# A change to a kernel

A Trainium2 kernel in raw Bass. Each change is traced through the code before it is run; then its result is given, and at the end why.

## The inputs

From the reference program:

~~~python
D_MODEL = 1024
BATCH = 1
SEQ = 512
DEPTH = 2
N_A = DEPTH // 2
N_B = DEPTH - N_A
PLE_DIM = 256
N_HEADS = 16
HEAD_DIM = 64
ROPE_DIM = 32
QK_DIM = HEAD_DIM + ROPE_DIM
Q_LORA = 384
KV_LORA = 256
MIX_WIDTH = N_HEADS * HEAD_DIM
MLA_IN = Q_LORA + KV_LORA + ROPE_DIM + MIX_WIDTH
SB_IN = 2 * MIX_WIDTH
ROPE_THETA = 10000.0
Q_BLOCK = 128
EPS = 1e-6
N_A_LAYERS = DEPTH // 2
N_B_LAYERS = DEPTH - N_A_LAYERS
CHUNK = 128
A_EXPAND = 2
A_WIDTH = A_EXPAND * D_MODEL
A_GROUPS = 16
A_GROUP_DIM = A_WIDTH // A_GROUPS
N_Q_HEADS = D_MODEL // HEAD_DIM
N_KV_HEADS = max(1, N_Q_HEADS // 8)
Q_PER_KV = N_Q_HEADS // N_KV_HEADS
B_WIDTH = N_Q_HEADS * HEAD_DIM
KV_WIDTH = N_KV_HEADS * HEAD_DIM
WINDOW = 128
EPS_2 = 1e-5
_drawn_inputs = setup_inputs
def setup_inputs(seed=0):
    out = dict(first_inputs(seed))
    for name, value in second_inputs(seed + 1).items():
        if name != "x":
            out[name + "_2"] = value
    return out
def setup_inputs(seed=0):
    import zlib
    import numpy as np
    out = dict(_drawn_inputs(seed))
    spreads = {}
    factors = {'mla_ln_g': 8.0,
     'mla_q_norm_g': 8.0,
     'mla_kv_norm_g': 8.0,
     'mla_q_head_g': 8.0,
     'mla_k_head_g': 8.0,
     'kv_ln_g': 8.0,
     'sb_ln_g': 8.0,
     'a_norm_g_2': 8.0,
     'a_ln_g_2': 31.36,
     'a_ln_b_2': 28.855,
     'a_bs_2': 8.0,
     'kv_norm_g_2': 23.258,
     'b_kv_2': 19.404,
     'b_norm_g_2': 21.512,
     'b_bq_2': 8.0,
     'b_sinks_2': 182.264,
     'final_norm_g_2': 20.359}
    for name, (base, spread) in spreads.items():
        noise = np.random.default_rng([zlib.crc32(name.encode()), seed]).standard_normal(out[name].shape)
        drawn = base * np.exp(spread * noise) if base else spread * noise
        out[name] = __import__('jax').numpy.asarray(drawn.astype(out[name].dtype))
    for name, factor in factors.items():
        out[name] = (out[name] * factor).astype(out[name].dtype)
    return out
~~~

## The kernel

This version passes the check below. Parts that the changes do not touch are left out, as marked.

~~~python
import numpy as np
from contextlib import ExitStack
import concourse.bass as bass
from concourse import mybir
F32 = mybir.dt.float32
F32R = mybir.dt.float32r
I32 = mybir.dt.int32
ALU = mybir.AluOpType
ACT = mybir.ActivationFunctionType
AX = mybir.AxisListType
P = 128
T = 512
# ... lines 13 to 15 left out
HEADS = 16
PAIRS = HEADS // 2
HD = 64
# ... lines 19 to 33 left out
def constants():
# ... lines 35 to 37 left out
    inv_swa = (np.float32(10000.0) ** (-np.arange(0, HD, 2, dtype=np.float32) / np.float32(HD))).astype(np.float32)
    ang = (np.arange(T, dtype=np.float32)[:, None] * inv_swa[None, :]).astype(np.float32)
    cos, sin = np.cos(ang), np.sin(ang)
    cos2 = np.concatenate([cos, cos], 1).reshape(MB, P, HD).transpose(1, 0, 2).reshape(P, MB * HD)
    sin2 = np.concatenate([-sin, sin], 1).reshape(MB, P, HD).transpose(1, 0, 2).reshape(P, MB * HD)
# ... lines 43 to 65 left out
class Chain:
# ... lines 67 to 78 left out
    def end(self, count):
        assert self.n - self.n0 == self.per, (self.n - self.n0, self.per)
        self.n, self.off = self.n0 + self.per * count, 0
# ... lines 82 to 85 left out
def build(nc, ctx, ins, out, cols):
    sems = {}
    def S(name):
        if name not in sems:
            sems[name] = ctx.enter_context(nc.semaphore(name))
        return sems[name]
# ... lines 92 to 107 left out
    SGM = at[0]
# ... lines 109 to 114 left out
    ident, keep_t, inv_mla = (cst[:, slice(*cols[n])] for n in ("ident", "keep_t", "inv_mla"))
# ... lines 116 to 130 left out
    def put(name, shape, kb, dt=F32, of=None):
        off = (R2 if of is None else of) + int(kb * 1024)
        assert of is not None or off + int(np.prod(shape[1:])) * 4 <= nc.sbuf_usable_end, name
        return nc.alloc_sbuf_tensor_at(name, shape, dt, offset=off)
# ... lines 135 to 139 left out
    p_tok = put("p_tok", [P, MB, PLE], 0, of=SGM)
# ... lines 141 to 143 left out
    q_tok = put("q_tok", [P, MB, HEADS * QK], 20)
    kv_tok = put("kv_tok", [P, MB, HEADS, 2 * HD], 44)
# ... lines 146 to 149 left out
    sq_tok = put("sq_tok", [P, MB, 4 * QK], 4, of=SGM)
    qT = [put(f"qT{s}", [P, T], 10 + 2 * s) for s in range(2)]
    kT = [put(f"kT{s}", [P, T], 14 + 2 * s) for s in range(2)]
    v_pair = put("v_pair", [P, MB, P], 18)
    q_ring = [put(f"q_ring{s}", [P, MB, QK], 76 + 1.5 * s) for s in range(2)]
    k_ring = [put(f"k_ring{s}", [P, MB, QK], 79 + 1.5 * s) for s in range(2)]
    rope = put("rope", [P, 5, MB, ROPE], 82)
    head_g = put("head_g", [P, 2, QK], 76)
    rope_b = [put(f"rope_b{s}", [P, MB, ROPE], 84.5 + 0.5 * s) for s in range(2)]
# ... lines 159 to 168 stand in the diff
    a_T = [put("a_T0", [P, TRI], 80), put("a_T1", [P, TRI], 4, of=SGM)]
    v_g = put("v_g", [P, GROUPS, MB, P], 0)
    ug = put("ug", [P, GROUPS, T], 32)
    wsT = put("wsT", [P, GROUPS, P], 64)
    ws_tok = put("ws_tok", [P, GROUPS, P], 72)
    bs_all = put("bs_all", [P, GROUPS, P], 72)
    v_ring = [put(f"v_ring{s}", [P, MB, P], 80 + 2 * s) for s in range(2)] + [put(f"v_ring{2 + s}", [P, MB, P], 2 * s, of=SGM) for s in range(2)]
    ln_g, ln_b = put("ln_g", [P, GW], 0, of=SG), put("ln_b", [P, GW], 8, of=SG)
# ... lines 177 to 179 left out
    k_dup = put("k_dup", [P, MB, 2, 2 * HD], 4)
# ... lines 181 to 187 left out
    bkv_all, bq_all = put("bkv_all", [P, KVW], 82), put("bq_all", [P, D], 0, of=SGM)
    cos2, sin2 = put("cos2", [P, MB, HD], 83), put("sin2", [P, MB, HD], 84)
    sink = put("sink", [P, HEADS], 85)
# ... lines 191 to 203 left out
    q_ss, k_ss = little(HEADS, MB), little(HEADS, MB)
# ... lines 205 to 210 left out
    minus_half = little(HEADS * MB)
# ... lines 212 to 239 left out
    LINEARS = [
        Linear("mla_cq", w_in, 8, columns(0, 672, 336), True, A0, items("h_mla")),
        Linear("mla_gate", w_in, 8, columns(672, 1696), False, A0, items("h_mla")),
        Linear("q_up", ins["mla_w_q_up"][0], 3, columns(0, HEADS * QK, 4 * QK), True, CQ[:3], IQ),
# ... lines 244 to 250 left out
        Linear("sb_q", w_sb, 8, columns(0, D), False, A1, items("h_sb")),
# ... lines 252 to 260 left out
        Linear("b_gate", w_b, 8, columns(D, 2 * D), False, A0, items("h_bq")),
# ... lines 262 to 267 left out
    group_read = []
    for L in LINEARS:
        lin[L.name] = L
        L.load0, L.group0 = len(loads), n_groups
        L.read, L.read0 = read_by.get(L.name, (L.name + "_read", 0))
        for g, (c0, w) in enumerate(L.groups):
            group_read.append((L.read, L.read0 + 4 * (g + 1)))
# ... lines 275 to 282 left out
    def end_load(name):
        return lin[name].load0 + lin[name].lpg * lin[name].n
# ... lines 285 to 287 left out
    def gain(name, k=0, rows=P):
        c = GAIN[name] + k
        return gains[0:rows, c:c + 1]
# ... lines 291 to 296 left out
    W_SCORES, W_PROBS, W_OUT, W_Q = (4, 6), 0, 2, 3
# ... lines 298 to 326 left out
    def _(pe):
# ... lines 328 to 331 left out
        def group(L, g, i=None, before={}):
            G = L.group0 + g
            for l, last in ((0, "o_read"), (1, "o2_read")):
                if G == lin[f"out{l}"].group0 + 1:
                    pe.wait_ge(S(last), HEADS)
# ... lines 337 to 339 left out
            if G == lin["b_out"].group0 + 1:
                pe.wait_ge(S("ow_read"), HEADS)
            if G == lin["g_g"].group0 + 1:
                pe.wait_ge(S("sv_read"), 4 + GROUPS)
            if G in norm_bank:
                pe.wait_ge(S("rstd_ok"), norm_bank[G])
            banks = ps[4 * (G % 2):4 * (G % 2) + 4]
            if G >= 2:
                pe.wait_ge(S(group_read[G - 2][0]), group_read[G - 2][1] + (0 if i is None else 8 * i))
# ... lines 349 to 356 left out
            for k in range(L.kt):
                r = L.load0 + g * L.lpg + k // 2
                if k % 2 == 0:
                    pe.wait_ge(S("lo_ready"), (r + 1) + (0 if i is None else 2 * L.lpg * i))
# ... lines 361 to 371 left out
                if k % 2 == 1 or k == L.kt - 1:
                    mm.then_inc(S("ring_used"), 1)
        def linear(name, r=None, before={}, late={}):
            L = lin[name]
            if name in LOOPED:
                with pe.Fori(0, L.n // 2) as i:
                    for g in range(2):
                        group(L, g, i)
            else:
                for g in range(L.n):
                    group(L, g, before=late if g == L.n - 1 else {} if g else before if r is None else norm(r, L.group0))
# ... lines 383 to 388 left out
        def norm(r, G):
            bank = ps[4 * ((G + 1) % 2) + 3]
            def sums():
                if r:
                    pe.wait_ge(S(group_read[G - 1][0]), group_read[G - 1][1])
# ... lines 394 to 414 left out
        def latents(first, last):
            def do():
                G = lin["q_up"].group0
                pe.wait_ge(S(group_read[G - 2][0]), group_read[G - 2][1])
                for k in range(first, last):
# ... lines 420 to 428 left out
        def to_T(s, ring, sem, bank=7):
# ... lines 430 to 439 left out
        def mla_scores(h, s, first):
# ... lines 441 to 443 left out
            for j in reversed(range(MB)):
                b, c = QRY_BANK[j]
                n = (j + 1) * P
                pe.matmul(ps[b][:, c:c + n], qT[s][0:QK, j * P:(j + 1) * P], kT[s][0:QK, 0:n],
                          start=j != 0, stop=False, skip_group_check=True)
                pe.matmul(ps[b][:, c + j * P:c + n], ident_r[:, :], causal_r[:, :], start=False, stop=True, skip_group_check=True)\
                    .then_inc(S("s_done"), 1)
        def mla_probs_T(h, first):
# ... lines 452 to 454 left out
            for n, q in enumerate(reversed(range(MB))):
# ... lines 456 to 461 left out
        def mla_values(h, pair, first):
            pe.wait_ge(S("pT_a"), h + 1)
            pe.wait_ge(S("pT_b"), h + 1)
            pe.wait_ge(S("v_ok"), pair + 1)
            if not first:
                pe.wait_ge(S("o_read"), h)
            for j in range(MB):
                t = pe.matmul(ps[6][:, j * P:T], v_pair[:, j, :], prT[:, KEY_COL[j]:KEY_COL[j] + T - j * P],
                              start=j == 0, stop=j == MB - 1, skip_group_check=True)
            t.then_inc(S("o_done"), 1)
        def mla_pair(i, first=False, last=False):
            a, b = 2 * i, 2 * i + 1
            mla_scores(a, 0, first)
            if first:
                pe.wait_ge(S(group_read[G + 3][0]), group_read[G + 3][1])
# ... lines 477 to 482 left out
            if not last:
                mla_q(a + 2, 0)
            mla_values(a, i, first)
            if not last:
                mla_k(a + 2, 0)
            mla_probs_T(b, False)
        G = lin["kv_up"].group0
        assert G % 2 == 0
        def first_head():
            pe.wait_ge(S(group_read[G + 2][0]), group_read[G + 2][1])
# ... lines 493 to 497 left out
        mla_pair(0, first=True)
        with pe.Fori(1, PAIRS - 1) as i:
            mla_pair(i)
        mla_pair(PAIRS - 1, last=True)
        def on_the_way(l):
# ... lines 503 to 509 left out
            def spatial_weights():
                pe.wait_ge(S("o2_read"), HEADS)
# ... lines 512 to 517 left out
            if l:
                return {2: extra_inputs, 6: spatial_weights}
            return {1: lambda: mla_values(HEADS - 1, PAIRS - 1, False), 2: extra_inputs}
        pe.wait_ge(S("pT_a"), HEADS)
        linear("out0", before=on_the_way(0))
        linear("proj0")
        linear("gate0")
# ... lines 525 to 540 stand in the diff
        def sb_tails(h, s):
            for j in reversed(range(MB)):
                b, c = KEY_BANK[j]
                if j in (0, MB - 1):
                    pe.wait_ge(S("sp_done"), 2 * h + (1 if j else 2))
                for k in range(j, MB):
                    n = T - k * P
                    to = ps[3 * s + b][:, c + (k - j) * P:c + (k - j) * P + n]
                    w = neg_tri_r if k == j else neg_one_r
                    pe.matmul(to, w[:, :], sp_h[:, KEY_COL[k]:KEY_COL[k] + n], start=False, stop=False, skip_group_check=True)
                    t = pe.matmul(to, w[:, :], sp_l[:, KEY_COL[k]:KEY_COL[k] + n], start=False, stop=k == MB - 1, skip_group_check=True)
            t.then_inc(S("tail_done"), 1)
        def sb_values(h, s, pair):
            pe.wait_ge(S("a_done"), h + 1)
            pe.wait_ge(S("v2_ok"), pair + 1)
            if not (isinstance(h, int) and h < 2):
                pe.wait_ge(S("o2_read"), h - 1)
            for j in range(MB):
                t = pe.matmul(ps[6 + s][:, j * P:T], v_pair2[:, j, :], a_T[s][:, KEY_COL[j]:KEY_COL[j] + T - j * P],
                              start=j == 0, stop=j == MB - 1, skip_group_check=True)
            t.then_inc(S("o2_done"), 1)
        def sb_step(h, s, pair, scores=True):
            sb_tails(h, s)
# ... lines 564 to 590 stand in the diff
        for s in range(2):
            sb_step(HEADS - 2 + s, s, PAIRS - 1, scores=False)
        sb_values(HEADS - 1, 1, PAIRS - 1)
        linear("out1", before=on_the_way(1))
        linear("proj1")
        linear("gate1")
        linear("g_v", 2)
        linear("g_u")
        assert lin["g_g"].group0 % 2 == 0
        with pe.Fori(0, GROUPS // 4) as i:
            for s in range(4):
# ... lines 602 to 605 left out
                for c in range(MB):
                    t = pe.matmul(ps[4 + s][:, c * P:(c + 1) * P], v_ring[s][:, c, :], wsT[:, bass.ds(g, 1), :],
                                  start=c == 0, stop=c == MB - 1, skip_group_check=True)
# ... lines 609 to 613 left out
        G = lin["b_gate"].group0
        assert G % 2 == 1
        def keys_and_q():
            pe.wait_ge(S(group_read[G][0]), group_read[G][1])
# ... lines 618 to 622 left out
            win_q(0, W_SCORES[0] + 1)
# ... lines 624 to 627 left out
        def win_scores(h, s, e):
            rows = slice(HD * s, HD * s + HD)
            for n in range(MB):
                bank, c = ps[W_SCORES[s] + n // 2], (n % 2) * 256
                q = bqT[rows, n * P:(n + 1) * P]
                if n == 0:
                    pe.matmul(bank[:, P:2 * P], q, k2T[rows, e, 0:P], start=True, stop=False, skip_group_check=True)
                    pe.matmul(bank[:, P:2 * P], ident_r[:, :], window_r[:, P:2 * P], start=False, stop=True, skip_group_check=True)
                else:
                    pe.matmul(bank[:, c:c + 256], q, k2T[rows, e, (n - 1) * P:(n + 1) * P], start=n == 2, stop=False, skip_group_check=True)
                    t = pe.matmul(bank[:, c:c + 256], ident_r[:, :], window_r[:, :], start=False, stop=True, skip_group_check=True)
            t.then_inc(S("w_done"), 1)
        def win_probs_T(s):
            for j in range(MB):
                bank, c = ps[W_PROBS + j // 2], (j % 2) * 256
# ... lines 643 to 646 left out
        def win_values(h, s, e, first=False):
# ... lines 648 to 650 left out
            for j in range(MB):
                n = min(256, T - j * P)
                t = pe.matmul(ps[W_OUT][:, j * P:j * P + n], v_dup[:, e, j, :], pwT[s][:, j, 0:n],
                              start=j == 0, stop=j == MB - 1, skip_group_check=True)
            t.then_inc(S("ow_done"), 1)
        def win_q(i, bank=W_Q):
            pe.wait_ge(S("bq_ok"), i + 1)
            if not (isinstance(i, int) and i == 0):
                pe.wait_ge(S("bqT_ok"), i)
            for m in range(MB):
                t = pe.transpose(ps[bank][:, m * P:(m + 1) * P], bqr[:, m, :], ident)
            t.then_inc(S("bqT_done"), 1)
        def win_step(h, s, i, before, after, q=True):
            if after is not None:
                if s == 0:
                    pe.wait_ge(S("bqT_ok"), i + 2)
                pe.wait_ge(S("wexp_done"), h + 1)
                win_scores(h + 2, s, after)
                if s == 1 and q:
# ... lines 670 to 681 stand in the diff
            for s in range(2):
                win_step(2 * i + s, s, i, 0, 0)
        for i in range(3, PAIRS):
            for s in range(2):
                win_step(2 * i + s, s, i, (2 * i + s - 1) // 8, 1 if i < PAIRS - 1 else None, q=i < PAIRS - 2)
        pe.wait_ge(S("wexp_done"), HEADS)
        linear("b_out", before={1: lambda: win_values(HEADS - 1, 1, 1)})
        for k in range(KD):
            pe.wait_ge(S("fin_ready"), k + 1)
            if k % 4 == 0:
                G = lin["b_out"].group0 + k // 4
                pe.wait_ge(S(group_read[G][0]), group_read[G][1])
            if k == 5:
                for n, (sem, count, t) in enumerate((("acc_done", 7 * 4 + 6, acc), ("sq_done", 8 * 4 + 8, sq[1]))):
                    pe.wait_ge(S(sem), count)
                    for m in range(MB):
                        last = pe.matmul(result_bank(3, 1)[:, T - MB + m:T - MB + m + 1], t[:, m * P:(m + 1) * P], ones[:, 0:1],
                                         start=n == m == 0, stop=n == 1, skip_group_check=True)
                last.then_inc(S("norm_done"), 1)
# ... lines 701 to 705 left out
    def _(act):
        link = Chain(act, S("act_chain"))
# ... lines 708 to 712 left out
        def split(r, i=None):
# ... lines 714 to 716 left out
            turn = 0 if i is None else i
            act.wait_ge(loaded[r % 4], 16 * (r // 4 + 1) + turn * 32)
            if r >= 2:
                act.wait_ge(S("ring_used"), r - 1 + turn * 8)
            act.activation(w_hi[r % 2][:, 0:nk, 0:w], stage[r % 4][:, 0:nk, 0:w], ACT.Copy).then_inc(S("hi_ready"), 1)
        def hi(s):
# ... lines 723 to 727 left out
            else:
                act.wait_ge(S("src_ready"), source(s))
                act.activation(h, src, ACT.Copy).then_inc(S("act_hi"), 1)
        def used(name):
            act.wait_ge(S("ring_used"), end_load(name))
        def group_done(L, g, i=None):
            act.wait_ge(S("ring_used"), L.load0 + (g + 1) * L.lpg + (0 if i is None else i * 2 * L.lpg))
        def linear(name, read=None, extra=(), first=None, further=False, near=False):
            L, extra = lin[name], list(extra)
            def reads(g, banks, i=None):
                if read:
                    if L.load0 + (g + 1) * L.lpg < len(loads):
                        group_done(L, g, i)
                    for n in banks:
                        read(L, g if i is None else g + 2 * i, n, ps[4 * ((L.group0 + g) % 2) + n])
            def groups(count, i=None):
                for g in range(count):
                    for j in range(L.lpg):
                        split_to(L.load0 + g * L.lpg + j + 1, i)
                        if g and j < 2:
                            reads(g - 1, range(4) if L.lpg == 1 else range(2 * j, 2 * j + 2), i)
                        if extra:
                            extra.pop(0)()
                end = L.load0 + count * L.lpg
                split_to(end + (0 if near else 1), i)
                if first:
                    first()
                reads(count - 1, range(2), i)
                if further:
                    split_to(end + 2, i)
                reads(count - 1, range(2, 4), i)
            if name in LOOPED:
                n = 3 if further else 1 if near else 2
                split_to(L.load0 + n - 1)
                assert ahead[0] == L.load0 + n
                with act.Fori(0, L.n // 2) as i:
                    ahead[0] = L.load0 + n
                    groups(2, i)
                ahead[0] = end_load(name) + n
            else:
                groups(L.n)
            assert not extra
# ... lines 770 to 774 left out
        def chunk(t, k):
            return t[:, k, :] if isinstance(k, int) else t[:, bass.ds(k, 1), :]
        def silu_gate(L, g, n, bank):
# ... lines 778 to 780 left out
        def copy_to(t):
            def read(L, g, n, bank):
                act.activation(chunk(t, 4 * g + n), bank[:, :], ACT.Copy).then_inc(S(L.read), 1)
# ... lines 784 to 792 left out
        act.preload_act_table_set("silu_and_others")
# ... lines 794 to 801 left out
        def the_masks():
            act.wait_ge(S("masks_in"), 16)
            m0 = cols["neg_tri"][0]
            for t, name in ((neg_tri_r, "neg_tri"), (causal_r, "causal"), (strict_r, "strict_t"), (window_r, "window")):
                a, b = cols[name]
                act.activation(t[:, :], masks[:, a - m0:b - m0], ACT.Copy).then_inc(S("masks_ok"), 1)
            act.wait_ge(S("cst_in"), 16)
            act.activation(ident_r[:, :], ident, ACT.Copy).then_inc(S("masks_ok"), 1)
        def nothing():
# ... lines 811 to 815 left out
        linear("mla_cq", extra=[nothing] * 3 + [the_masks, sin_cos])
        def latent_squares():
            act.wait_ge(S("mla_cq_read"), 8)
            for m in range(MB):
                for (a, b), to in (((0, Q_LORA), lat_ss[:, m:m + 1]), ((Q_LORA, Q_LORA + KV_LORA), lat_ss[:, MB + m:MB + m + 1]),
                                   ((Q_LORA + KV_LORA, 672), kr_ss[:, m, :])):
                    last = act.activation(lat_sq[:, m, a:b], proj[:, m, a:b], ACT.Square, accum_out=to)
            last.then_inc(S("lat_sq"), 1)
# ... lines 824 to 826 left out
        linear("mla_gate", silu_gate, [latent_squares] + [nothing] * 5 + [lambda: latents(0, 3), lambda: latents(3, 5)])
# ... lines 828 to 844 left out
        def k_squares(g):
            act.wait_ge(S("kv_up_read"), MB * (g + 1))
            squares(kv_tok[:, :, 4 * g:4 * g + 4, 0:HD], 4 * HD, lin["q_up"].n + g)
        act.wait_ge(S("kr_ok"), 1)
        linear("q_up", q_read)
        def head_T(h, s, sem, to, g, ok, bank=7):
            act.wait_ge(S(sem), h + 1)
            if not (isinstance(h, int) and h < 2):
# ... lines 853 to 857 left out
        linear("kv_up", kv_read, [nothing, lambda: act.preload_act_table_set("exp_and_others"), nothing, first_head], near=True)
        def probs(h, s, first=False, between=None):
            if not first:
                act.wait_ge(S("pT_done"), h)
            for r, j in enumerate(reversed(range(MB))):
# ... lines 863 to 867 left out
                scale = q_ss[:, h, j:j + 1] if isinstance(h, int) else q_ss[:, bass.ds(h, 1), j]
                act.activation(pr[:, QRY_COL[j]:QRY_COL[j] + n], ps[b][:, c:c + n], ACT.Exp, bias=nb[:, j:j + 1],
                               scale=scale, accum_out=ssum[:, j:j + 1]).then_inc(S("exp_done"), 1)
        def probs_T(h, first=False):
# ... lines 872 to 874 left out
            act.activation(prT[:, 0:T], ps[3][:, :], ACT.Copy).then_inc(S("pT_a"), 1)
        def o_hi(pair, buf, sem, name):
            act.wait_ge(S(sem), 2 * pair + 2)
            act.activation(chunk(buf, pair), tmp[0][:, :], ACT.Copy).then_inc(S("act_hi"), 1)
        def mla_pair(i, first=False, last=False):
# ... lines 880 to 884 left out
            hs = slice(2 * i, 2 * i + 2) if isinstance(i, int) else bass.ds(2 * i, 2)
            act.activation(v_pair[:, :, :].rearrange("p m (a d) -> p m a d", a=2), kv_tok[:, :, hs, HD:2 * HD], ACT.Copy)\
# ... lines 887 to 892 left out
            probs(b, 1, between=None if last else lambda: head_T(a + 2, 0, "qT_done", qT, "q", "qT_ok"))
            if not last:
                head_T(a + 2, 0, "kT_done", kT, "k", "kT_ok")
            probs_T(b)
        mla_pair(0, first=True)
        with act.Fori(1, PAIRS - 1) as i:
            mla_pair(i)
        mla_pair(PAIRS - 1, last=True)
# ... lines 901 to 919 left out
        def rest_of_layer(l, r, after):
            linear(f"out{l}", x_hi(l), [nothing, lambda: extra_inputs(l)])
# ... lines 922 to 931 left out
        linear("sh_k", None, [nothing] * 3 + [hi_two("h_sb", t) for t in range(4)])
        linear("sh_v", normed_rows(v_sh, 1))
        linear("sb_gate", silu_gate)
        def soft(h, s, first=False):
            done = []
            for p, (parts_, a, b) in enumerate(PIECES):
                act.wait_ge(S("z_done"), 2 * h + (p + 1))
                if not first:
                    act.wait_ge(S("sp_done"), 2 * (h - 1))
                for bank, c, n in parts_:
                    t = act.activation(sp[s][:, c:c + n], ps[3 * s + bank][:, 0:n], ACT.Abs)
                done.append(link.mark(t))
            for p, (_, a, b) in enumerate(PIECES):
                link.wait(done[p])
                done[p] = link.mark(act.activation(sp[s][:, a:b], sp[s][:, a:b], ACT.Exp, scale=-1.0))
            for p, (_, a, b) in enumerate(PIECES):
                link.wait(done[p])
                act.activation(sp[s][:, a:b], sp[s][:, a:b], ACT.Ln, bias=1.0).then_inc(S("soft_done"), 1)
        def weights(h, s, first=False):
            act.wait_ge(S("tail_done"), h + 1)
            if not first:
                act.wait_ge(S("o2_done"), h - 1)
            for b, (c, n) in enumerate(((0, T), (T, 384), (896, 384))):
                t = act.activation(a_T[s][:, c:c + n], ps[3 * s + b][:, 0:n], ACT.Exp)
            t.then_inc(S("a_done"), 1)
        def sb_values(i, first=False):
            if not first:
# ... lines 959 to 986 stand in the diff
        def v_read(L, g, n, bank):
            if g == 0 and n == 0:
                act.wait_ge(S("nrm_ok"), 3)
            act.activation(v_g[:, 4 * g:4 * g + 4, n, :], bank[:, :].rearrange("p (g d) -> p g d", g=4), ACT.Identity,
                           scale=nrm[:, n:n + 1]).then_inc(S(L.read), 1)
        def g_silu(L, g, n, bank):
# ... lines 993 to 997 left out
            for m in (n - 1, n):
                act.wait_ge(S("src_ready"), 4 * g + (m + source(first_item["y"])))
                act.activation(chunk(yh, 4 * g + m), tmp[m % 2][:, :], ACT.Copy).then_inc(S("act_hi"), 1)
        linear("g_v", v_read)
        linear("g_u", near=True)
        act.wait_ge(S("v_done"), 2 * MB)
        with act.Fori(0, GROUPS // 4) as i:
            for s in range(4):
                g = 4 * i + s
                act.wait_ge(S("sv_free"), g + 1)
                act.activation(v_ring[s][:, :, :], v_g[:, bass.ds(g, 1), :, :], ACT.Copy).then_inc(S("vr_ok"), 1)
        act.preload_act_table_set("silu_and_others")
        linear("g_g", g_silu, further=True)
        def x_square(r, after=None):
# ... lines 1012 to 1020 left out
        linear("b_q", None, [nothing] * 3 + [hi_two("h_bkv", t) for t in range(4)])
        linear("b_kv")
        def win_q(i, first=False, bank=W_Q):
            act.wait_ge(S("bqT_done"), i + 1)
            if not first:
                act.wait_ge(S("w_done"), 2 * i)
            act.activation(bqT[:, :], ps[bank][:, :], ACT.Copy, scale=HD ** -0.5).then_inc(S("bqT_ok"), 1)
        def win_probs(h, s):
            act.wait_ge(S("wnb_done"), h + 1)
            if not (isinstance(h, int) and h < 2):
                act.wait_ge(S("wT_done"), h - 1)
            for n in range(MB):
                a = P if n == 0 else 0
                c = (n % 2) * 256
                act.activation(pw[s][:, n, a:256], ps[W_SCORES[s] + n // 2][:, c + a:c + 256], ACT.Exp, bias=nb_w[s][:, n:n + 1],
                               accum_out=ssum_w[s][:, n:n + 1])
            act.activation(es_w[s], es_w[s], ACT.Exp).then_inc(S("wexp_done"), 1)
        def win_probs_T(h, s):
            act.wait_ge(S("wT_done"), h + 1)
            if not (isinstance(h, int) and h < 2):
                act.wait_ge(S("ow_done"), h - 1)
            flat = pwT[s][:, :, :].rearrange("p j c -> p (j c)")
            act.activation(flat[:, 0:T], ps[W_PROBS][:, :], ACT.Copy)
            act.activation(flat[:, T:T + 384], ps[W_PROBS + 1][:, 0:384], ACT.Copy).then_inc(S("pwT_ok"), 1)
        def win_pair(i, first=False, second_last=False, last=False):
            a, b = 2 * i, 2 * i + 1
            win_probs(b, 1)
# ... lines 1048 to 1050 left out
            if not last:
                win_probs(a + 2, 0)
                if not second_last:
                    win_q(i + 2)
            win_probs_T(b, 1)
        def keys_and_q():
            for e in range(2):
# ... lines 1058 to 1065 stand in the diff
        win_pair(PAIRS - 2, second_last=True)
        win_pair(PAIRS - 1, last=True)
        split_to(lin["b_out"].load0 + 1)
        o_hi(PAIRS - 1, a0h, "ow_read", "o_b")
        linear("b_out", x_square(4))
        act.wait_ge(S("nrm_ok"), 5)
        for h in range(2):
# ... lines 1073 to 1077 left out
    def _(dve):
        link = Chain(dve, S("dve_chain"))
# ... lines 1080 to 1084 left out
        def split(r, i=None):
# ... lines 1086 to 1088 left out
            dve.wait_ge(S("hi_ready"), r + 1 + (0 if i is None else 8 * i))
            dve.tensor_tensor(w_lo[r % 2][:, 0:nk, 0:w], stage[r % 4][:, 0:nk, 0:w], w_hi[r % 2][:, 0:nk, 0:w], ALU.subtract)\
               .then_inc(S("lo_ready"), 1)
        def lo(s):
# ... lines 1093 to 1095 left out
            if name in ROUND:
                dve.scalar_tensor_tensor(l, xT[:, k, :], gain(name, k), h, ALU.mult, ALU.subtract).then_inc(S("act_lo"), 1)
            else:
                dve.tensor_tensor(l, src, h, ALU.subtract).then_inc(S("act_lo"), 1)
# ... lines 1100 to 1102 left out
        def group_done(L, g, i=None):
            dve.wait_ge(S("ring_used"), L.load0 + (g + 1) * L.lpg + (0 if i is None else i * 2 * L.lpg))
        def linear(name, read=None, extra=(), then=None, first=None, further=False, near=False):
            L, extra = lin[name], list(extra)
            def reads(g, banks, i=None):
                if read:
                    if L.load0 + (g + 1) * L.lpg < len(loads):
                        group_done(L, g, i)
                    at = g if i is None else g + 2 * i
                    for n in banks:
                        read(L, at, n, ps[4 * ((L.group0 + g) % 2) + n])
                        if then and n % 2:
                            then(at, n - 1)
            def groups(count, i=None):
                for g in range(count):
                    for j in range(L.lpg):
                        split_to(L.load0 + g * L.lpg + j + 1, i)
                        if g and j < 2:
                            reads(g - 1, range(4) if L.lpg == 1 else range(2 * j, 2 * j + 2), i)
                        if extra:
                            extra.pop(0)()
                end = L.load0 + count * L.lpg
                split_to(end + (0 if near else 1), i)
                if first:
                    first()
                reads(count - 1, range(2), i)
                if further:
                    split_to(end + 2, i)
                reads(count - 1, range(2, 4), i)
            if name in LOOPED:
                n = 3 if further else 1 if near else 2
                split_to(L.load0 + n - 1)
                assert ahead[0] == L.load0 + n
                with dve.Fori(0, L.n // 2) as i:
                    ahead[0] = L.load0 + n
                    groups(2, i)
                ahead[0] = end_load(name) + n
            else:
                groups(L.n)
            assert not extra
        def chunk(t, k):
            return t[:, k, :] if isinstance(k, int) else t[:, bass.ds(k, 1), :]
# ... lines 1145 to 1165 left out
        def nothing():
            pass
        def normed_to(t, r, scale=None):
            def read(L, g, n, bank):
                dve.wait_ge(S("rstd_ok"), r + 1)
                k = 4 * g + n
                to = t[n % 2][:, :] if isinstance(t, list) else chunk(t, k)
                if isinstance(t, list):
                    dve.wait_ge(S("sgm_free"), k + 1)
                if scale is None:
# ... lines 1176 to 1274 left out
        G = lin["kv_up"].n - 1
        linear("kv_up", head_sums(k_ss, 4 * HD, "k", (G,)), near=True)
        dve.wait_ge(S("q_ss_ok"), 4)
        def maxima(h):
# ... lines 1279 to 1282 left out
            last = None
            for r, j in enumerate(reversed(range(MB))):
# ... lines 1285 to 1289 left out
                last = (j, n)
# ... lines 1291 to 1297 left out
        def probs_T(h, first=False):
# ... lines 1299 to 1303 left out
        def o_gate(h, s, pair, bank, done, read, name):
            dve.wait_ge(S(done), h + 1)
            dve.wait_ge(S("act_lo"), pair + first_item[name])
            rows = slice(HD * s, HD * s + HD)
            g = sg[rows, pair, :] if isinstance(pair, int) else sg[rows, bass.ds(pair, 1), :]
            dve.tensor_tensor(tmp[0][rows, :], bank[rows, :], g, ALU.mult).then_inc(S(read), 1)
        def o_lo(pair, h, l, name):
            dve.wait_ge(S("act_hi"), pair + (first_item[name] + 1))
            dve.tensor_tensor(chunk(l, pair), tmp[0][:, :], chunk(h, pair), ALU.subtract).then_inc(S("act_lo"), 1)
        def mla_pair(i, first=False):
# ... lines 1314 to 1328 left out
        mla_pair(0, first=True)
# ... lines 1330 to 1362 left out
        def rest_of_layer(l, r, after, meanwhile=nothing):
# ... lines 1364 to 1379 left out
        def soft(h, s, first=False):
            done = []
            for p, (parts_, a, b) in enumerate(PIECES):
                dve.wait_ge(S("soft_done"), 2 * h + (p + 1))
                for bank, c, n in parts_:
                    t = dve.scalar_tensor_tensor(sp[s][:, c:c + n], ps[3 * s + bank][:, 0:n], 0.0, sp[s][:, c:c + n], ALU.max, ALU.add)
                link(t)
                if not first and p == 0:
                    dve.wait_ge(S("tail_done"), h)
                link(dve.tensor_copy(sp_h[:, a:b], sp[s][:, a:b]))
                dve.tensor_tensor(sp_l[:, a:b], sp[s][:, a:b], sp_h[:, a:b], ALU.subtract).then_inc(S("sp_done"), 1)
        def sb_pair(i, first=False, second=False):
            a, b = 2 * i, 2 * i + 1
            if not first:
                soft(a, 0)
                if not second:
                    o_lo(i - 2, a0h, a0l, "o_sb")
                o_gate(a - 2, 0, i - 1, ps[6], "o2_done", "o2_read", "o_sb")
            soft(b, 1)
            if not first:
                o_gate(a - 1, 1, i - 1, ps[7], "o2_done", "o2_read", "o_sb")
        linear("sb_q", normed_to(qT_sb, 1, HD ** -0.5), [nothing] * 7 + [lambda: soft(0, 0, first=True)], near=True)
        dve.wait_ge(S("sg_ready"), 16)
        sb_pair(0, first=True)
        sb_pair(1, second=True)
# ... lines 1405 to 1436 left out
        def two_gated(g, n):
# ... lines 1438 to 1446 left out
            for s, k in enumerate(ks):
                dve.wait_ge(S("act_hi"), k + (first_item["y"] + 1))
                dve.tensor_tensor(chunk(yl, k), tmp[s][:, :], chunk(yh, k), ALU.subtract).then_inc(S("act_lo"), 1)
        linear("g_u", normed_to(ug, 2), [v_moments] + [v_normed(m) for m in range(MB)], near=True)
        dve.wait_ge(S("bs_in"), 16)
        with dve.Fori(0, GROUPS // 4) as i:
            for s in range(4):
                g = 4 * i + s
                dve.wait_ge(S("sv_free"), g + 5)
                bias = bs_all[:, bass.ds(g, 1), :].to_broadcast([P, MB, P])
                dve.tensor_tensor(v_g[:, bass.ds(g, 1), :, :], ps[4 + s][:, :].rearrange("p (c t) -> p c t", c=MB), bias, ALU.add)\
# ... lines 1458 to 1460 left out
        def add_x(r, after=None):
# ... lines 1462 to 1475 left out
        linear("b_q", normed_rows(bq_tok, bq_all), [nothing, nothing, norm(3, 1e-5, "b_q")] + [lo_two("h_bkv", t) for t in range(4)])
        linear("b_kv", normed_rows(bkv_tok, bkv_all))
        def win_maxima(h, s):
# ... lines 1479 to 1482 left out
            link(dve.tensor_scalar(nb_w[s], mx, (sink[:, h:h + 1] if isinstance(h, int) else sink[:, bass.ds(h, 1)]), -1.0, ALU.max, ALU.mult))
            dve.tensor_scalar(es_w[s], nb_w[s], (sink[:, h:h + 1] if isinstance(h, int) else sink[:, bass.ds(h, 1)]), None, ALU.add).then_inc(S("wnb_done"), 1)
# ... lines 1485 to 1492 left out
        def win_pair(i, first=False, last=False):
            a, b = 2 * i, 2 * i + 1
            win_normalize(a, 0)
            if not last:
# ... lines 1497 to 1500 left out
            if not last:
# ... lines 1502 to 1504 left out
        linear("b_gate", normed_to(sg, 3), [nothing] * 7 + [lambda: win_maxima(0, 0)], near=True)
        win_maxima(1, 1)
        dve.wait_ge(S("sg_ready"), 24)
        win_pair(0, first=True)
        with dve.Fori(1, PAIRS - 1) as i:
            link.begin(i, 1, 8)
            win_pair(i)
        link.end(PAIRS - 2)
        win_pair(PAIRS - 1, last=True)
        split_to(lin["b_out"].load0 + 1)
        o_gate(HEADS - 1, 1, PAIRS - 1, ps[W_OUT], "ow_done", "ow_read", "o_b")
# ... lines 1516 to 1523 left out
    def _(pool):
        link = Chain(pool, S("pool_chain"))
# ... lines 1526 to 1529 left out
        for w, name in enumerate(("mla_q_head_g", "mla_k_head_g")):
# ... lines 1531 to 1540 left out
        def chunk(t, k):
            return t[:, k, :] if isinstance(k, int) else t[:, bass.ds(k, 1), :]
# ... lines 1543 to 1559 left out
        def mla_head(h, s, first=False):
            if not first:
                pool.wait_ge(S("kT_done"), h - 1)
            one = isinstance(h, int)
            q = q_tok[:, :, h * QK:(h + 1) * QK] if one else q_tok[:, :, bass.ds(h * QK, QK)]
            k = kv_tok[:, :, h, 0:HD] if one else kv_tok[:, :, bass.ds(h, 1), 0:HD]
            r = k_ss[:, h, :] if one else k_ss[:, bass.ds(h, 1), :]
            r = r.rearrange("p (m o) -> p m o", o=1) if one else r.rearrange("p o m -> p m o")
            pool.tensor_copy(q_ring[s][:, :, 0:HD], q[:, :, 0:HD])
            rotate(q_ring[s][:, :, HD:QK], q[:, :, HD:QK], 0, s, "qk_ring")
            pool.tensor_tensor(k_ring[s][:, :, 0:HD], k, r.to_broadcast([P, MB, HD]), ALU.mult)
            pool.tensor_tensor(k_ring[s][:, :, HD:QK], rope[:, 4, :, :], r.to_broadcast([P, MB, ROPE]), ALU.mult)\
# ... lines 1572 to 1577 left out
        for g in range(2, 4):
            head_root(k_ss, "k_ss", g)
        pool.wait_ge(S("k_ss_ok"), 4)
        with pool.Fori(2, PAIRS) as i:
            link.begin(i, 2, 2)
            for s in range(2):
                mla_head(2 * i + s, s)
# ... lines 1585 to 1613 stand in the diff
        pool.wait_ge(S("o2_read"), HEADS)
        pool.dma_start(ln_g[:, :], ins["a_ln_g_2"][0].partition_broadcast(P)).then_inc(S("ln_in"), 16)
        pool.dma_start(ln_b[:, :], ins["a_ln_b_2"][0].partition_broadcast(P)).then_inc(S("ln_in"), 16)
        root(nrm, MB, "nrm_in", 3, "nrm_ok")
        pool.wait_ge(S("ws_T"), 4)
        pool.dma_start(bs_all[:, :, :].rearrange("p g t -> p (g t)"), ins["a_bs_2"][0].rearrange("g t -> (g t)").partition_broadcast(P))\
            .then_inc(S("bs_in"), 16)
        root(bn_rs, MB, "bn_in", 1, "bn_ok")
# ... lines 1622 to 1637 left out
        def rotate_pair(src):
# ... lines 1639 to 1642 left out
            pool.tensor_tensor(r, src, table(cos2, 0, HD), ALU.mult)
            pool.tensor_tensor(t[:, :, :, 0:32], src[:, :, :, 32:HD], table(sin2, 0, 32), ALU.mult)
            link(pool.tensor_tensor(t[:, :, :, 32:HD], src[:, :, :, 0:32], table(sin2, 32, HD), ALU.mult))
# ... lines 1646 to 1649 left out
        for half in range(2):
            pool.tensor_tensor(k_dup[:, :, :, half * HD:(half + 1) * HD], r, t, ALU.add).then_inc(S("kv_dup"), 1)
        for half in range(2):
            pool.tensor_copy(v_dup[:, :, :, half * HD:(half + 1) * HD].rearrange("p e m d -> p m e d"),
# ... lines 1654 to 1657 left out
        def win_rotate(i):
            if not (isinstance(i, int) and i == 0):
                pool.wait_ge(S("bqT_done"), i)
            r, t = rotate_pair((bq_tok[:, :, i * P:(i + 1) * P] if isinstance(i, int) else bq_tok[:, :, bass.ds(i * P, P)]).rearrange("p m (e d) -> p m e d", e=2))
            pool.tensor_tensor(bqr[:, :, :], bqr[:, :, :], bq_t[:, :, :], ALU.add).then_inc(S("bq_ok"), 1)
        def win_o_lo(i):
            pool.wait_ge(S("act_hi"), i + (first_item["o_b"] + 1))
            pool.tensor_tensor(chunk(a0l, i), tmp[0][:, :], chunk(a0h, i), ALU.subtract).then_inc(S("act_lo"), 1)
        win_rotate(0)
        with pool.Fori(1, 3) as i:
            link.begin(i, 1, 1)
            win_rotate(i)
        link.end(2)
        with pool.Fori(3, PAIRS) as i:
# ... lines 1672 to 1674 left out
        link.end(PAIRS - 3)
# ... lines 1676 to 1682 left out
def kernel(**inputs):
# ... lines 1684 to 1689 left out
    for name in ("mla_q_head_g", "mla_k_head_g"):
        gains += [np.reshape(inputs[name], -1)[:HD], np.ones(P - HD, inputs[name].dtype)]
# ... lines 1692 to 1699 left out
~~~

## The check

Each version is built for the chip and then run in the instruction-level simulator with its race detector on. The run must end, and the outputs must be finite and agree with the reference within bounds. A version can fail by a data race, a semaphore race, a deadlock, NaN or inf, wrong values, a read of memory that it has not written, or a refusal by the build. The simulator fills memory that was never written with NaN and refuses most reads of bytes that still belong to an earlier tile. The race detector takes semaphore waits and drains, with what follows from them, as order. Queue order serves between TensorE's matmuls and transposes, except in the row-tile case below; on another engine it does not order a compute instruction's write after an earlier compute instruction's read, whatever the distance. It also counts as data races, when nothing orders them, two engines on one PSUM bank and 32-partition quadrant, reads included; two matmuls from different row tiles of one tiling mode into one bank and quadrant; and two Pool instructions in which different Q7 cores both read or both write the same 16 partitions, the cores being counted from each operand's start partition. A wait on an engine's compute instruction covers its earlier compute instructions. Most reads of SBUF or PSUM bytes last written under another tensor's name are refused, padding included.

## Change 1, to the kernel above

~~~diff
--- before.py
+++ after.py
@@ -159,10 +159,16 @@
     kT_sh = put("kT_sh", [P, KD, T], 32)
     v_sh = put("v_sh", [P, MB, D], 48)
     qT_sb = put("qT_sb", [P, KD, T], 64)
-    kq_h = [put(f"kq_h{s}", [P, T], 12 + 2 * s, F32R) for s in range(2)]
-    kq_l = [put(f"kq_l{s}", [P, T], 28 + 2 * s, F32R) for s in range(2)]
-    kq0_h = [put(f"kq0_h{s}", [P, T], 2 * s, F32R, of=SGM) for s in range(2)]
-    kq0_l = [put(f"kq0_l{s}", [P, T], 4 + 2 * s, F32R, of=SGM) for s in range(2)]
+    k_both = [put(f"k_both{s}", [P, T], 12 + 2 * s, F32R) for s in range(2)]
+    q_both = [put(f"q_both{s}", [P, T], 28 + 2 * s, F32R) for s in range(2)]
+    q_low = put("q_low", [P, T], 26, F32R)
+    KQ = k_both, q_both, q_low
+    k_both0 = [put(f"k_both0{s}", [P, T], 2 * s, F32R, of=SGM) for s in range(2)]
+    q_both0 = [put(f"q_both0{s}", [P, T], 4 + 2 * s, F32R, of=SGM) for s in range(2)]
+    q_low0 = put("q_low0", [P, T], 8, F32R, of=SGM)
+    KQ0 = k_both0, q_both0, q_low0
+    def head_rows(s, other=False):
+        return slice(HD * (s ^ other), HD * (s ^ other) + HD)
     v_pair2 = put("v_pair2", [P, MB, P], 10)
     sp = [put(f"sp{s}", [P, TRI], 5 * s) for s in range(2)]
     sp_h, sp_l = put("sp_h", [P, TRI], 16, F32R), put("sp_l", [P, TRI], 21, F32R)
@@ -525,16 +531,15 @@
         linear("sh_k", 1)
         linear("sh_v")
         linear("sb_gate")
-        def sb_scores(h, s, kq_h, kq_l):
+        def sb_scores(s, kq):
+            kb, qb, ql = kq[0][s], kq[1][s], kq[2]
             for j in reversed(range(MB)):
                 b, c = KEY_BANK[j]
                 n = T - j * P
                 bank = ps[3 * s + b]
-                rows = slice(HD * s, HD * s + HD)
                 kk, qq = slice(j * P, (j + 1) * P), slice(j * P, T)
-                pe.matmul(bank[:, c:c + n], kq_h[0][rows, kk], kq_h[1][rows, qq], start=j != 2, stop=False, skip_group_check=True)
-                pe.matmul(bank[:, c:c + n], kq_h[0][rows, kk], kq_l[1][rows, qq], start=False, stop=False, skip_group_check=True)
-                pe.matmul(bank[:, c:c + n], kq_l[0][rows, kk], kq_h[1][rows, qq], start=False, stop=False, skip_group_check=True)
+                pe.matmul(bank[:, c:c + n], kb[:, kk], qb[:, qq], start=j != 2, stop=False, skip_group_check=True)
+                pe.matmul(bank[:, c:c + n], kb[head_rows(s), kk], ql[head_rows(s), qq], start=False, stop=False, skip_group_check=True)
                 t = pe.matmul(bank[:, c:c + P], ident_r[:, :], strict_r[:, :], start=False, stop=False, skip_group_check=True)
                 if j < 2:
                     t.then_inc(S("z_done"), 1)
@@ -564,27 +569,32 @@
             sb_values(h - 1, 1 - s, pair if s else pair - 1)
             if scores:
                 pe.wait_ge(S("kq_ok"), h + 3)
+                pe.wait_ge(S("q_twice"), h + 3)
                 pe.wait_ge(S("a_done"), h + 1)
-                sb_scores(h + 2, s, kq_h, kq_l)
+                sb_scores(s, KQ)
         G = lin["sb_q"].group0
         assert G % 2 == 0
         def first_scores():
             pe.wait_ge(S(group_read[G][0]), group_read[G][1])
-            pe.wait_ge(S("kq_ok"), 2)
-            sb_scores(0, 0, kq0_h, kq0_l)
+            pe.wait_ge(S("kq_ok"), 1)
+            pe.wait_ge(S("q_twice"), 1)
+            sb_scores(0, KQ0)
         linear("sb_q", late={6: first_scores})
         sb_tails(0, 0)
         read, n = group_read[G + 1]
         pe.wait_ge(S(read), n - 2)
-        sb_scores(1, 1, kq0_h, kq0_l)
+        pe.wait_ge(S("kq_ok"), 2)
+        pe.wait_ge(S("q_twice"), 2)
+        sb_scores(1, KQ0)
         pe.wait_ge(S(read), n)
         sb_values(0, 0, 0)
         for h in range(2):
             if h:
                 sb_tails(h, h)
             pe.wait_ge(S("kq_ok"), h + 3)
+            pe.wait_ge(S("q_twice"), h + 3)
             pe.wait_ge(S("a_done"), h + 1)
-            sb_scores(h + 2, h, kq_h, kq_l)
+            sb_scores(h, KQ)
         with pe.Fori(1, PAIRS - 1) as i:
             for s in range(2):
                 sb_step(2 * i + s, s, i)
@@ -670,12 +680,15 @@
                     win_q(i + 2)
             if before is not None:
                 win_values(h - 1, 1 - s, before, first=isinstance(h, int) and h == 1)
+            if before is None:
+                pe.wait_ge(S(read), n)
             pe.wait_ge(S("pw_ok"), h + 1)
             win_probs_T(s)
         linear("b_gate", late={4: keys_and_q, 6: first_scores})
         win_scores(1, 1, 0)
-        pe.wait_ge(S(group_read[G + 1][0]), group_read[G + 1][1])
-        win_q(1)
+        read, n = group_read[G + 1]
+        pe.wait_ge(S(read), n - 3)
+        win_q(1, W_PROBS)
         win_step(0, 0, 0, None, 0)
         win_step(1, 1, 0, 0, 0)
         with pe.Fori(1, 3) as i:
@@ -959,28 +972,44 @@
                 act.wait_ge(S("o2_done"), 2 * i)
             vs = v_sh[:, :, i * P:(i + 1) * P] if isinstance(i, int) else v_sh[:, :, bass.ds(i * P, P)]
             act.activation(v_pair2[:, :, :], vs, ACT.Copy).then_inc(S("v2_ok"), 1)
-        def sb_pair(i, first=False, last=False):
+        def q_twice(pair, s, kq):
+            q = qT_sb[head_rows(s), pair, :] if isinstance(pair, int) else qT_sb[head_rows(s), bass.ds(pair, 1), :]
+            act.activation(kq[1][s][head_rows(s, True), :], q, ACT.Copy).then_inc(S("q_twice"), 1)
+        def sb_pair(i, first=False, second_last=False, last=False):
             a, b = 2 * i, 2 * i + 1
+            if first:
+                act.wait_ge(S("ring_used"), end_load("sb_q"))
+                for s in range(2):
+                    q_twice(1, s, KQ)
             weights(a, 0, first)
             sb_values(i, first)
+            if not first and not last:
+                act.wait_ge(S("z_done"), 4 * i + 4)
+                q_twice(i + 1, 1, KQ)
             if first:
                 soft(b, 1, first)
             if not last:
                 soft(a + 2, 0)
             weights(b, 1, first)
+            if not last and not second_last:
+                act.wait_ge(S("z_done"), 4 * i + 6)
+                q_twice(i + 2, 0, KQ)
             if not first:
                 o_hi(i - 1, a0h, "o2_read", "o_sb")
             if not last:
                 soft(b + 2, 1)
         def first_soft():
+            act.wait_ge(S("sb_q_read"), 4)
+            for s in range(2):
+                q_twice(0, s, KQ0)
             act.preload_act_table_set("natural_log_exp_and_others")
-            soft(0, 0, first=True)
-        linear("sb_q", extra=[nothing] * 7 + [first_soft], near=True)
+        linear("sb_q", extra=[nothing] * 6 + [first_soft, lambda: soft(0, 0, first=True)], near=True)
         sb_pair(0, first=True)
-        with act.Fori(1, PAIRS - 1) as i:
+        with act.Fori(1, PAIRS - 2) as i:
             link.begin(i, 1, 8)
             sb_pair(i)
-        link.end(PAIRS - 2)
+        link.end(PAIRS - 3)
+        sb_pair(PAIRS - 2, second_last=True)
         sb_pair(PAIRS - 1, last=True)
         o_hi(PAIRS - 1, a0h, "o2_read", "o_sb")
         rest_of_layer(1, 2, "h_g")
@@ -1058,8 +1087,8 @@
                 act.wait_ge(S("k2_T"), e + 1)
                 act.activation(k2T[:, e, :], ps[W_SCORES[1] + e][:, :], ACT.Copy).then_inc(S("k2_ok"), 1)
             win_q(0, first=True, bank=W_SCORES[0] + 1)
-        linear("b_gate", silu_gate, [nothing] * 6 + [keys_and_q, lambda: win_probs(0, 0)], near=True)
-        win_q(1)
+        linear("b_gate", silu_gate, [nothing] * 6 + [keys_and_q, lambda: win_probs(0, 0)], near=True, first=lambda: win_q(1, bank=W_PROBS))
+        act.preload_act_table_set("exp_and_others")
         win_pair(0, first=True)
         with act.Fori(1, PAIRS - 2) as i:
             win_pair(i)
@@ -1585,29 +1614,32 @@
         link.end(PAIRS - 2)
         root(nrm, MB, "nrm_in", 2, "nrm_ok")
         pool.wait_ge(S("x_new"), 16)
-        def kq_parts(to_h, to_l, pair, rows, done):
+        def kq_parts(pair, s, kq):
+            kb, qb, ql = kq[0][s], kq[1][s], kq[2]
             def of_pair(t, cs=slice(0, T)):
-                return t[rows, pair, cs] if isinstance(pair, int) else t[rows, bass.ds(pair, 1), cs]
-            for n, t in enumerate((kT_sh, qT_sb)):
-                last = pool.tensor_copy(to_h[n][rows, :], of_pair(t))
+                return t[head_rows(s), pair, cs] if isinstance(pair, int) else t[head_rows(s), bass.ds(pair, 1), cs]
+            for t, h in ((kT_sh, kb), (qT_sb, qb)):
+                last = pool.tensor_copy(h[head_rows(s), :], of_pair(t))
             link(last)
-            for n, t in enumerate((kT_sh, qT_sb)):
+            for t, h, l in ((kT_sh, kb, kb[head_rows(s, True), :]), (qT_sb, qb, ql[head_rows(s), :])):
                 for c in (T // 2, 0):
                     cs = slice(c, c + T // 2)
-                    last = pool.tensor_tensor(to_l[n][rows, cs], of_pair(t, cs), to_h[n][rows, cs], ALU.subtract)
-            last.then_inc(S("kq_ok"), done)
+                    last = pool.tensor_tensor(l[:, cs], of_pair(t, cs), h[head_rows(s), cs], ALU.subtract)
+            last.then_inc(S("kq_ok"), 1)
         pool.wait_ge(S("sh_k_read"), 8)
         pool.wait_ge(S("sb_q_read"), 4)
-        kq_parts(kq0_h, kq0_l, 0, slice(0, P), 2)
+        for s in range(2):
+            kq_parts(0, s, KQ0)
         pool.wait_ge(S("ring_used"), end_load("sb_q"))
-        kq_parts(kq_h, kq_l, 1, slice(0, P), 2)
+        for s in range(2):
+            kq_parts(1, s, KQ)
         pool.wait_ge(S("z_done"), 4)
         extra_input(1)
         with pool.Fori(2, PAIRS) as i:
             link.begin(i, 2, 2)
             for s in range(2):
                 pool.wait_ge(S("z_done"), 4 * i + (2 * s - 2))
-                kq_parts(kq_h, kq_l, i, slice(HD * s, HD * s + HD), 1)
+                kq_parts(i, s, KQ)
         link.end(PAIRS - 2)
         pool.wait_ge(S("kq_ok"), HEADS)
         pool.dma_start(ws_tok[:, :, :], ins["a_ws_2"][0].rearrange("g t s -> t g s")).then_inc(S("ws_in"), 16)
~~~

### Trace

1. Hunks in order.
 - Allocation: the four `kq*` lists become `k_both` (12–16 KB of R2), `q_both` (28–32), `q_low` (26–28), and in SGM `k_both0` (0–4), `q_both0` (4–8), `q_low0` (8–10). `head_rows` is added.
 - PE scores: one 128-row matmul plus one 64-row matmul replace three 64-row ones. New waits on `q_twice`; the first `kq_ok` wait becomes 1, with 2 before head 1.
 - PE window: `win_q(1)` goes to bank 0 after `n - 3`; the wait for `n` moves into `win_step`.
 - ACT stick-breaking: new `q_twice` copies, loop shortened to `PAIRS - 2`, one peeled pair.
 - ACT window: `win_q(1)` is passed as `first=`, and a table preload is added.
 - Pool: `kq_parts` works on one head per call, and k's low part goes to the other 64 partitions.

2. Space. `sp_l` is 1280 floats, 21–26 KB, so `q_low` at 26–28 meets `q_both` at 28 exactly. `sq_tok` (4·384 floats = 6 KB at 4) already reaches SGM+10, so `q_low0` ends inside used space. The names `k_both0`, `k_both1`, `k_both00`, `k_both01` are distinct. Nothing collides here.

3. Does the sum stay right? For s=0, `kb` rows 0–63 hold k high and rows 64–127 k low; `qb` holds q high in both halves. `kb[:, kk]` with `qb[:, qq]` gives kh·qh + kl·qh, and the 64-row matmul adds kh·ql. All 128 rows of `kb` and `qb` have writers: Pool copy and subtract, and ACT `q_twice`. `ql` is read only at `head_rows(s)`, which Pool writes. The values agree with the old three products. The 64-row tile is always at row 64·s in a given bank, so two row tiles of one mode do not meet there.

4. Pool cores. Every operand of `kq_parts` has 64 partitions starting at 0 or 64, so counted from the start each 16-partition block always belongs to the same core of 0–3. `link(last)` stands between copy and subtract. The loop has two links per trip, matching `link.begin(i, 2, 2)`. The total is 2+2+12 = 16 increments of `kq_ok`, as `HEADS` requires. The body of `extra_input(1)` is left out.

5. Start of the phase. ACT pops `first_soft` at group 1, j=2. It waits for `sb_q_read` 4, which DVE reaches at j=0 and j=1 of that group, needing ACT splits already issued. PE takes `kq_ok` 1 and `q_twice` 1 in `first_scores`. The eight extras are all popped. `a_T[1]` (SGM 4–9) is written after `tail_done` 2, behind head 1's scores, so the KQ0 reads are over. No cycle appears.

6. Counts of `q_twice`: 2 in `first_soft`, 4 at the head of `sb_pair(0)`, 5 after `q_twice(2, 0)` there. Trips i=1..5 add two each, giving 15; `sb_pair(6)` adds `q_twice(7, 1)`, giving 16. PE needs h+3 for head h+2.
 - First trip: head 4 needs 5, set after `z_done` 6, which is head 2's scores.
 - Middle trip, i=3: `z_done` 16 frees slot 1 (head 7) for `q_twice(4, 1)`, then `z_done` 18 frees slot 0.
 - Last: `z_done` 28 frees slot 1 of head 13 for `q_twice(7, 1)`.
 The other-half writes to `q_both` are therefore ordered after PE's reads. ACT's chain takes 8 marks per trip over 5 trips, matching `link.end(PAIRS - 3)`.

7. `q_twice` also makes ACT a reader of `qT_sb`, which only Pool read in this phase before. Who writes those bytes next? `qT_sb` is `[P, KD, T]` at 64: 2 KB per pair, 64–80 KB of R2, pair 7 at 78–80. `ws_tok` is `put("ws_tok", [P, GROUPS, P], 72)`: 16·128·4 = 8 KB, 72–80. So it lies on pairs 4 to 7 of `qT_sb`, on all partitions.

8. What stands before that write? After the loop: `pool.wait_ge(S("kq_ok"), HEADS)` and then `pool.dma_start(ws_tok[...])`, with nothing between. `kq_ok` 16 is incremented by Pool alone, at the end of `kq_parts(7, 1, KQ)`. It used to cover every `qT_sb` read; it says nothing of ACT.

9. Does an earlier Pool wait bring ACT in? The last is `z_done` 4·7+2−2 = 28, head 13's scores. PE had waited there for `q_twice` 14, which is pair 6's second copy. `q_twice(7, 0)` is increment 15, required first by head 14's scores (`z_done` 29 and 30). `q_twice(7, 1)` is increment 16, required only by head 15. Neither is behind `z_done` 28.

10. Run by hand: ACT in `sb_pair(6)` does `weights(12)`, then `sb_values`, then waits for `z_done` 28, then reads `qT_sb[64:128, 7, :]`. Pool, released by the same 28, runs two copies and four half-width subtracts, then issues the DMA. No semaphore runs from ACT's copy to Pool before the DMA. The DMA writes 78–80 KB unordered with ACT's read: a race on SBUF, on every schedule as far as order goes. If the DMA wins, ACT would read bytes under another name.

11. Window part. `b_gate` group 1 uses banks 0–3; `n - 3` = 5 means that one bank of it, bank 0, has been read if counted in bank order. PE's `win_q(1, W_PROBS)` writes bank 0. ACT reads it under `bqT_done` 2 and `w_done` 2. In `win_step(0, …)` PE waits for `bqT_ok` 2 and then `read` ≥ n before `win_probs_T` writes banks 0 and 1, so both earlier readers are covered. ACT's earlier `win_q(1)` depends on DVE's bank-0 read, while DVE waits for `sg_ready` 24 only later. The body of `silu_gate` is left out. No cycle is visible.

12. Weighing: scores, counts, slot reuse and the window order hold on the printed lines. The one fault is the reuse of `qT_sb`'s upper half by the `ws_tok` DMA, held only by Pool's own `kq_ok` while ACT's `q_twice(7, ·)` reads are unordered with it. The forecast is that the detector reports a data race between the `ws_tok` DMA and ACT's copy from `qT_sb`, before any value could be compared.

Verdict before the run: it fails with a data race (chance of passing: 6 in 100).

### Result

The version failed with a data race.

~~~text
RaceCondition: Single-core race (core 0)
WRITE(ws_tok_136) without proper synchronization with prior op READ(qT_sb_115) which is Activation instruction #515, but this WRITE is only synchronized with Activation instructions through #514. The current op is SDMA packets on SWDGE queue 0 (qPoolDynamic) engines 0,1,2,3,4,5,6,7,8,9,10,11,12,13,14,15 (#4 on engine 0).
Prior Instruction I-7702 : ACT Activation out=[dt.float32r@q_both0_118_set+32768:[[512, 64], [1, 512]]] in=[dt.float32@qT_sb_115_set:R[Activation_tmp_7700][[4096, 64], [1, 512]], 0, 1, 0] func=ActivationFunctionType.Copy  update:S[q_twice]++1
Current Instruction I-11215 :  PL DMACopy wait:S[kq_ok]>=16 out=[dt.float32@ws_tok_136_set:[[2048, 128], [128, 16], [1, 128]]] in=[dt.float32@in_a_ws_2_set:[[128, 128], [16384, 16], [1, 128]]] queue=qPoolDynamic mode=Copy oob_is_err=True cce_op=AluOpType.bypass single_packet=False ant_dge_precooked=False  update:S[ws_in]+=16
~~~

## Trying a fix

Steps 7 to 10 found this fault. The WRITE to `ws_tok_136` waits for `kq_ok` 16 alone, while Activation #515, I-7702, writing `q_both0_118` at +32768, is the loop's `q_twice(i + 2, 0, KQ)`. Pool must wait for all 16 `q_twice` increments before the DMA.

~~~diff
--- before.py
+++ after.py
@@ -1643,4 +1643,5 @@
         link.end(PAIRS - 2)
         pool.wait_ge(S("kq_ok"), HEADS)
+        pool.wait_ge(S("q_twice"), HEADS)
         pool.dma_start(ws_tok[:, :, :], ins["a_ws_2"][0].rearrange("g t s -> t g s")).then_inc(S("ws_in"), 16)
         pool.wait_ge(S("o2_read"), HEADS)
~~~

The 16 increments are 2 + 2 + 1 + 10 + 1, all on ACT, so the wait covers both copies of pair 7 and every earlier ACT read of `qT_sb`. The last copy needs only `z_done` 28, which Pool has already passed, so no cycle arises. The remaining risk is a second fault in the window part, where `win_q(1)` moved to bank 0 and `silu_gate` is left out; its printed order holds, so a pass is likely. Chance of passing: 85 in 100.

The patched version passed the check.

The run confirms the repair in the simulator; the patched version was not run on a chip. The wait cures the fault, adds only the order that the DMA needs, and keeps the whole change. The forecast's "The last copy needs only `z_done` 28" is false: ACT first passes `tail_done` 13 and `o2_done` 12. Neither depends on a later Pool instruction, so no cycle follows. The window hunks were not tested alone.

## Why change 1 failed

Before the change Pool was the only reader of `qT_sb` in this phase, so its own `kq_ok` 16 protected the `ws_tok` DMA. The waits or explicit drains before a write to reused bytes must together cover every engine that still reads them, directly or through other waits. The message shows that rule, and the Trainium skill's overview page likewise says that engines are ordered only through semaphores. A chip is exposed too: a late copy would take spatial weights for q. That timing was not run.

The trace in hindsight. The forecast of the trace was right, and by the real cause. Steps 7 to 10 decided it, and the placement and counts in them hold when recounted.

Step 10 ran `q_twice(7, 1)` by hand, while the message names a copy from the loop, likely increment 15, which step 9 had also listed.

Step 11 rested on left-out lines: `read_by` and the `silu_gate` body. The patched version keeps that window order and the score products of step 3, so the simulator accepted both, and no second fault showed.

To carry over. When a change gives a buffer a reader on another engine, find the next tensor placed on those bytes and check that the waits before its first write cover the new reader, directly or through other waits, and not only the engine that used to be the sole one.
